# A change to a kernel

A Trainium2 kernel in Tile for eight cores. Each change is traced through the code before it is run; then its result is given, and at the end why.

## The inputs

From the reference program:

~~~python
D_MODEL = 1024
BATCH = 1
SEQ = 256
DEPTH = 2
CTX_LEN = 256
GRID_W = 64
N_MOD = 9
D_FF = 2816
NORM_EPS = 1e-6
RWKV_HEAD = 64
D_RWKV = 3 * D_MODEL // 4
RWKV_HEADS = D_RWKV // RWKV_HEAD
DECAY_RANK = 64
ICLR_RANK = 64
GATE_RANK = 128
DECAY_SCALE = 0.606531
GN_EPS = 64e-5
D_FOURIER = D_MODEL // 4
FOURIER_GROUPS = 4
FOURIER_GROUP = D_FOURIER // FOURIER_GROUPS
D_A_IN = 3 * D_RWKV + DECAY_RANK + ICLR_RANK + GATE_RANK
D_EVEN_IN = D_A_IN + D_FOURIER
D_MIX_EVEN = D_RWKV + D_FOURIER
D_CONV = 3 * D_MODEL // 4
CONV_WIDTH = 31
POOL_WIDTHS = (2, 4, 8, 16)
D_POOL = D_MODEL // 4
POOL_GROUP = D_POOL // len(POOL_WIDTHS)
D_ODD_IN = 2 * D_CONV + D_POOL
D_MIX_ODD = D_CONV + D_POOL
kernel_name = 'hybrid_rwkv7_fnet_conformer_pool_dit'
~~~

The reference program's inputs, by name, type and shape, before any split over the cores:

~~~text
x: bfloat16 [1, 256, 1024]
c: bfloat16 [1, 1024]
ctx: bfloat16 [1, 256, 1024]
c_ctx: bfloat16 [1024]
ada_w: bfloat16 [2, 1024, 9216]
ada_b: bfloat16 [2, 9216]
norm_g: bfloat16 [2, 3, 1024]
ffn1_w_gu: bfloat16 [2, 1024, 5632]
ffn1_w_down: bfloat16 [2, 2816, 1024]
ffn2_w_gu: bfloat16 [2, 1024, 5632]
ffn2_w_down: bfloat16 [2, 2816, 1024]
e_w_in: bfloat16 [1, 1024, 2816]
e_mu: bfloat16 [1, 2560]
e_w0: bfloat16 [1, 2, 768]
e_w_up: bfloat16 [1, 2, 64, 768]
e_a0: bfloat16 [1, 2, 768]
e_a_up: bfloat16 [1, 2, 64, 768]
e_g_up: bfloat16 [1, 128, 768]
e_k_k: bfloat16 [1, 768]
e_k_a: bfloat16 [1, 768]
e_r_k: bfloat16 [1, 768]
e_gn_w: bfloat16 [1, 768]
e_gn_b: bfloat16 [1, 768]
e_w_out: bfloat16 [1, 1024, 1024]
o_w_in: bfloat16 [1, 1024, 1792]
o_conv_w: bfloat16 [1, 31, 768]
o_conv_b: bfloat16 [1, 768]
o_cnorm_g: bfloat16 [1, 768]
o_pool_w: bfloat16 [1, 4, 64, 64]
o_pool_scale: bfloat16 [1, 256]
o_w_out: bfloat16 [1, 1024, 1024]
final_g: bfloat16 [1024]
~~~

## The kernel

This version passes the check below. Parts that the changes do not touch are left out, as marked.

~~~python
import numpy as np
import ml_dtypes
import concourse.bass as bass
from concourse import mybir
AX = ("core_a", "core_b", "hbm")
G8 = [list(range(8))]
BF = mybir.dt.bfloat16
F32 = mybir.dt.float32
U16 = mybir.dt.uint16
ALU = mybir.AluOpType
ACT = mybir.ActivationFunctionType
MUL, ADD, SUB, MAX = ALU.mult, ALU.add, ALU.subtract, ALU.max
# ... lines 13 to 25 left out
def _consts():
    p = np.arange(128)
    s, t = p[:, None], p[None, :]
    same = (s // 64) == (t // 64)
    cols, off = [], {}
    def put(name, a):
        off[name] = sum(c.shape[1] for c in cols)
        cols.append(np.asarray(a, np.float32).reshape(128, -1))
    put("ident", np.eye(128))
    put("ones", np.ones((128, 128)))
    put("zero", np.zeros((128, 128)))
# ... lines 37 to 52 left out
    cc, sc = np.cos(ang) / 128.0, -np.sin(ang) / 128.0
    put("fc", np.concatenate([np.block([[cc, z], [z, cc]]), np.block([[sc, z], [z, sc]])], 1))
    n = np.arange(256)
    at = 2 * np.pi * np.outer(n, n) / 256.0
    for tt in range(2):
        put("ct%d" % tt, np.cos(at)[tt * 128:(tt + 1) * 128])
        put("st%d" % tt, np.sin(at)[tt * 128:(tt + 1) * 128])
    return np.concatenate(cols, 1).astype(ml_dtypes.bfloat16), off
def _pool_table():
    out = np.zeros((4, 128, 512), np.float32)
    n = 256
    for gi, w in enumerate((2, 4, 8, 16)):
        m = np.zeros((n, n))
        for t in range(n):
            lo, hi = max(t - w // 2, 0), min(t + (w - 1 - w // 2), n - 1)
            m[lo:hi + 1, t] += 1.0 / (hi - lo + 1)
            m[t, t] -= 1.0
        out[gi] = m.reshape(2, 128, n).transpose(1, 0, 2).reshape(128, 512)
    return out.astype(ml_dtypes.bfloat16)
def _core_table():
    out = np.zeros((8, 128, 2), np.float32)
    out[:6, :, 0] = 1.0
    out[6:, :, 1] = 1.0
    return out
def kernel(tc, ins, outs):
    nc = tc.nc
    V, S, PE, GP = nc.vector, nc.scalar, nc.tensor, nc.gpsimd
    carr, coff = _consts()
    cdram = nc.inline_tensor(carr, name="kconst")
    pdram = nc.inline_tensor(_pool_table(), name="kpool")
    mdram = nc.inline_tensor(_core_table(), name="kcore")
    with tc.tile_pool(name="sb", bufs=1) as sb, \
            tc.tile_pool(name="wk", bufs=2) as wk, \
            tc.tile_pool(name="pm", bufs=4, space=bass.MemoryType.PSUM) as pm, \
# ... lines 87 to 111 stand in the diff
            return pm.tile([128, 512], F32, name="mm_%d" % cnt[0], tag="mm")
        def AU():
            cnt[0] += 1
            return px.tile([128, 512], F32, name="au_%d" % cnt[0], tag="au")
        pid = nc.sync.partition_id()
        hc = pid % 6
        pid_a = nc.scalar.partition_id()
        last = {}
        def D(out, in_, after=None):
            i = nc.sync.dma_start(out=out, in_=in_)
            for a in ([] if after is None else [after]):
                tc.add_manual_dep(i.ins, a.ins.name,
                                  mybir.DependencyInfo(mybir.DependencyClass.Sync, mybir.DependencyReason.DATA),
                                  reason="bulk load behind an exchange")
            return i
        cst = T([128, carr.shape[1]], BF, "cst")
        def C(name, n=128):
            return cst[:, coff[name]:coff[name] + n]
        c8 = T([128, 2, 8], BF, "c8")
        vb = T([128, 80], BF, "vb")
        S.dma_start(out=vb[:, 0:18], in_=ins["ada_b"].rearrange("l (j c) -> c (l j)", c=1024)[bass.ds(pid_a * 128, 128), :], allow_slow_non_contiguous=True)
        S.dma_start(out=vb[:, 18:24], in_=ins["norm_g"].rearrange("l n p -> p (l n)"), allow_slow_non_contiguous=True)
        S.dma_start(out=c8[:, 0, :], in_=ins["c"][0, :].rearrange("(p k) -> p k", p=128))
        S.dma_start(out=c8[:, 1, :], in_=ins["c_ctx"][:].rearrange("(p k) -> p k", p=128))
        S.dma_start(out=cst[:, 0:256], in_=cdram[:, 0:256])
        V.memset(vb[:, 24:80], 0.0)
        NV = 80
        vf = T([128, NV], F32, "vf")
        vcol = {}
        nv = [0]
        def vec(eng, name, src, n=1, p0=0, p1=128, after=None):
            vcol[name] = nv[0]
            i = eng.dma_start(out=vb[p0:p1, nv[0]:nv[0] + n], in_=src, allow_slow_non_contiguous=True)
            if after is not None:
# ... lines 146 to 151 left out
        def vv(name, i=0):
            return vf[:, vcol[name] + i:vcol[name] + i + 1]
        vcol["ab0"], vcol["ab1"], vcol["ng"] = 0, 9, 18
        nv[0] = 24
        V.tensor_copy(vf[:, 0:24], vb[:, 0:24])
        ada = {}
        def load_ada(l, js, after=None):
            for j in js:
                ada[l, j] = W([128, 8, 128], BF, "ada", 5)
                D(ada[l, j][:], ins["ada_w"][l, :, bass.ds(j * 1024 + pid * 128, 128)].rearrange("(p k) c -> p k c", p=128), after)
        load_ada(0, (1,))
        xt = [W([128, 2, 128], BF, "xt", 2) for _ in range(2)]
        D(xt[1][:], ins["ctx"][0].rearrange("(q p) c -> p q c", p=128))
        load_ada(0, (0,))
        D(xt[0][:], ins["x"][0].rearrange("(q p) c -> p q c", p=128))
        def load_gu(name, l, after=None, w=None, qs=(0, 1)):
            if w is None:
# ... lines 169 to 173 left out
        def load_dn(name, l, after=None):
# ... lines 175 to 183 left out
        GP.memset(pw[:], 0.0)
        pbm = T([128, 2, 256], BF, "pbm")
        mx = tc.alloc_tile_pool(name="mx", bufs=1)
        ewp = tc.alloc_tile_pool(name="ewp", bufs=1)
        ew = ewp.tile([128, 8, 768], BF, name="ew")
        wuw = mx.tile([128, 2, 128], BF, name="wuw")
        wua = mx.tile([128, 2, 128], BF, name="wua")
        gup = mx.tile([128, 128], BF, name="gup")
        ewo = mx.tile([128, 8, 128], BF, name="ewo")
        xww = mx.tile([128, 2, 256], BF, name="xww")
        GP.memset(wuw[:], 0.0)
        GP.memset(wua[:], 0.0)
        GP.memset(xww[:], 1.0)
        ewin = ins["e_w_in"][0]
        def load_ew(i, o, after=None):
            D(ew[:, :, 128 * i:128 * (i + 1)], ewin[:, bass.ds(o, 128)].rearrange("(k p) c -> p k c", p=128), after)
        def loads_b(after):
            D(cst[:, 256:], cdram[:, 256:], after)
            load_ada(0, (4, 3), after)
# ... lines 203 to 217 left out
        def loads_c(after):
# ... lines 219 to 227 left out
            vec(Q, "cw", ins["o_conv_w"][0].rearrange("w c -> c w"), 31, 0, 96, after=after)
# ... lines 229 to 233 left out
        GP.memset(nhalf[:], -0.5)
# ... lines 235 to 243 left out
        def order(inst, after):
            tc.add_manual_dep(inst.ins, after.ins.name,
                              mybir.DependencyInfo(mybir.DependencyClass.NoSync, mybir.DependencyReason.DATA),
                              reason="issue order")
        def do_mod(l, j, after=None):
            ps = AU()
            for k in range(8):
                m = PE.matmul(ps[:, 0:2], lhsT=ada[l, j][:, k, :], rhs=csil[:, k, :], start=(k == 0), stop=(k == 7))
                if after is not None:
                    order(m, after)
# ... lines 254 to 261 left out
        for s in (1, 0):
            ps = AU()
            for q in range(2):
                PE.matmul(ps[:, q * 128:(q + 1) * 128], lhsT=xt[s][:, q, :], rhs=C("ident"), start=True, stop=True)
# ... lines 266 to 272 left out
        def stats(src, dst, np_=128, eps=1024e-6 / 8):
            sq = W([128, 256], BF, "sq")
            nt = src.shape[-1]
            if np_ < 128:
                V.memset(sq[:], 0.0)
            S.activation(sq[0:np_, 0:nt], src, ACT.Square)
            ps = AU()
            nq = nt // 128
            for q in range(nq):
                PE.matmul(ps[:, q:q + 1], lhsT=sq[:, q * 128:(q + 1) * 128], rhs=C("ones", 1), start=True, stop=True)
            return V.tensor_scalar(dst, ps[:, 0:nq], eps, None, op0=ADD)
        def allgather(pay, w, stream):
            if w == 256:
                ag = W([128, 8, 262], BF, "ag262", 2)[:, :, 0:256]
            else:
                ag = W([128, 8, w], BF, "ag%d" % w, {262: 2, 132: 3, 130: 2}.get(w, 1))[:]
            with tc.collective(replica_groups=G8, shared_outs=[ag], sems=1, stream=stream) as cc:
                inc = cc.remote_dma_broadcast_einops(ag.bitcast(U16), pay[:].bitcast(U16), remote_sem=cc.sems[0], repeat="R p f -> S p R f")
                last["trig"] = cc.last_trigger
                cc.wait_inc(cc.sems[0], inc, acquire=[ag])
            return ag
        def alltoall(src, stream, nt, after=None):
# ... lines 295 to 298 left out
            with tc.collective(replica_groups=G8, shared_outs=[ag], sems=1, stream=stream) as cc:
                inc = cc.remote_dma_broadcast_einops(ag, src[:], remote_sem=cc.sems[0], rearrange="R p S f -> S p R f")
                last["trig"] = cc.last_trigger
                if after is not None:
                    order(cc.last_trigger, after)
                cc.wait_inc(cc.sems[0], inc, acquire=[ag])
            return ag
        def norm_send(s, l, n):
# ... lines 307 to 313 left out
            last["pay%d" % s] = stats(src, pay[:, nt + 2:w].bitcast(F32))
            return allgather(pay, w, "s%d" % s)
        def rstd_tok(st):
            nq = st.shape[-1]
            red = W([128, 2], F32, "red")
            V.reduce_sum(red[:, 0:nq], st.rearrange("p r t -> p t r"), axis=mybir.AxisListType.X)
            rs = W([128, 2], F32, "rs")
            GP.tensor_tensor(rs[:, 0:nq], red[:, 0:nq], nhalf[:, 0:nq], op=ALU.pow)
            return rs
        def rstd_bcast(st, nch):
            nq = st.shape[-1]
# ... lines 325 to 329 left out
            for q in range(nq):
                for e in range(2):
                    PE.matmul(ps[:, q * 128:(q + 1) * 128], lhsT=hl[:, e, q:q + 1].to_broadcast([128, 128]), rhs=C("ident"),
# ... lines 333 to 337 left out
        def ffn(s, l, n, gu, dn, hn, tanh=False, ag=None, mods=(), after=None, bbs=None, own=True):
            nt, ms = NT[s], int(s == 1)
            if ag is None:
# ... lines 341 to 344 left out
            for i, (m0, mn) in enumerate(MT):
# ... lines 346 to 349 left out
                for q, ps, o in ((0, pg, 0), (1, pu, uo)):
                    for k in range(8):
                        last["gu%d" % s] = PE.matmul(ps[0:mn, o:o + nw], lhsT=gu[:, k, q * 352 + m0:q * 352 + m0 + mn], rhs=ag[:, k, 0:nw],
# ... lines 353 to 356 left out
                if rb is None:
                    rb = rstd_bcast(ag[:, :, nt + 2:].bitcast(F32), 1024)
                for i_, mn_, pg_, pu_, uo_ in ev:
                    if own:
                        bb = W([128, 2], F32, "bb", 8)
                        bbs.append(bb)
                        V.tensor_scalar(bb[0:mn_, 0:1], pg_[0:mn_, nt:nt + 1], 0.5 if tanh else 1.0, None, op0=MUL)
                        V.tensor_copy(bb[0:mn_, 1:2], pu_[0:mn_, uo_ + nt:uo_ + nt + 1])
                    bb = bbs[i_]
                    g = W([128, 256], F32, "g", 2)[0:mn_, 0:nt]
                    u = W([128, 256], F32, "u", 2)[0:mn_, 0:nt]
                    sg = W([128, 256], F32, "sg", 2)[0:mn_, 0:nt]
                    V.tensor_tensor(g, pg_[0:mn_, 0:nt], rb[0:mn_, 0:nt], op=MUL)
                    V.tensor_tensor(u, pu_[0:mn_, uo_:uo_ + nt], rb[0:mn_, 0:nt], op=MUL)
                    if tanh:
                        S.activation(sg, g, ACT.Tanh, scale=0.5, bias=bb[0:mn_, 0:1])
                        gb = W([128, 256], F32, "gb", 1)[0:mn_, 0:nt]
                        S.activation(gb, g, ACT.Identity, scale=0.5, bias=bb[0:mn_, 0:1])
                        gu_ = W([128, 256], F32, "g", 2)[0:mn_, 0:nt]
                        V.scalar_tensor_tensor(gu_, u, bb[0:mn_, 1:2], gb, op0=ADD, op1=MUL)
                        V.scalar_tensor_tensor(act[0:mn_, i_, :], sg, 1.0, gu_, op0=ADD, op1=MUL)
                    else:
                        S.activation(sg, g, ACT.Silu, bias=bb[0:mn_, 0:1])
                        V.scalar_tensor_tensor(act[0:mn_, i_, :], u, bb[0:mn_, 1:2], sg, op0=ADD, op1=MUL)
                ev = []
            for j in mods:
                do_mod(l, j)
            yield
            snd = W([128, 8, nt], BF, "snd%d" % nt, 1 if nt == 256 else 2)
            per = 512 // nt
            nb = 8 // per
            for m2 in range(nb):
                ps = MM()
                for e in range(per):
                    m = m2 * per + e
                    for i, (m0, mn) in enumerate(MT):
                        last["dn%d" % s] = PE.matmul(ps[:, e * nt:(e + 1) * nt], lhsT=dn[0:mn, i, m * 128:(m + 1) * 128],
                                                     rhs=act[0:mn, i, :], start=(i == 0), stop=(i == 2))
                dst = snd[:, m2 * per:m2 * per + per, :].rearrange("p a b -> p (a b)")
# ... lines 396 to 402 stand in the diff
            yield
            ps = AU()
            for k in range(8):
                PE.matmul(ps[:, 0:nt], lhsT=C("ident"), rhs=rc[:, k, :], start=(k == 0), stop=(k == 7))
            o = hn[:] if s < 2 else hn[:, (s - 2) * 128:(s - 1) * 128]
            V.scalar_tensor_tensor(o, ps[:, 0:nt], gate[:, l, n, ms:ms + 1], hcur[s], op0=MUL, op1=ADD)
            hcur[s] = o
            yield
        PEQ = {mybir.EngineType.PE}
        def step(g, k=1):
            for _ in range(k):
                next(g)
        def send(s, l, n):
            pays[s] = norm_send(s, l, n)
        def set_halves():
            hcur[2], hcur[3] = h[0][:, 0:128], h[0][:, 128:256]
        def ffn_chain(stages, mods=(), hook=None, fill=lambda: None):
            set_halves()
            gens = []
            hn = None
            for l, n, gu, dn in stages:
                hn = W([128, 256], F32, "h0", 3)
                bbs = []
                gens.append((ffn(2, l, n, gu, dn, hn, bbs=bbs), ffn(3, l, n, gu, dn, hn, bbs=bbs, own=False)))
            for s in (2, 3):
                send(s, *stages[0][0:2])
            step(gens[0][0])
            for i, (a, b) in enumerate(gens):
                nxt = i + 1 < len(gens)
                step(a, 2)
                fill()
# ... lines 434 to 444 left out
                    step(gens[i + 1][0])
                step(b)
                if nxt:
                    send(3, *stages[i + 1][0:2])
                    fill()
                    if hook is not None:
                        hook(last["pay3"])
            h[0] = hn
        def outproj(pay, w, gcol, s, l):
            ag = allgather(pay, 256, "s%d" % s)
            ps = AU()
            for k in range(8):
                PE.matmul(ps[:, 0:256], lhsT=w[:, k, :], rhs=ag[:, k, :], start=(k == 0), stop=(k == 7))
            hn = W([128, 256], F32, "h%d" % s, 3 - s)
            V.scalar_tensor_tensor(hn[:], ps[:, 0:256], gcol, h[s][:], op0=MUL, op1=ADD)
            h[s] = hn
        half_ka = T([128, 4], F32, "half_ka")
        ha0 = T([128, 2], F32, "ha0")
        mus = T([128, 5, 2], F32, "mus")
        rkb = T([128, 128], BF, "rkb")
        def mixer_consts():
            order(V.tensor_copy(hm[:], C("hm", 2)), last["snd1"])
            order(V.tensor_copy(vf[:, 24:36], vb[:, 24:36]), last["snd1"])
            V.tensor_scalar(half_ka[:, 0:1], vv("e_k_a"), 0.5, None, op0=MUL)
            V.tensor_scalar(half_ka[:, 1:2], vv("e_k_a"), -0.5, 1.0, op0=MUL, op1=ADD)
            V.tensor_scalar(ha0[:], vf[:, vcol["a0"]:vcol["a0"] + 2], 0.5, None, op0=MUL)
            m5 = vf[:, vcol["mu_r"]:vcol["mu_r"] + 5]
            V.tensor_scalar(mus[:, :, 0], m5, -1.0, 1.0, op0=MUL, op1=ADD)
            V.tensor_scalar(mus[:, :, 1], m5, 0.5, None, op0=MUL)
            V.tensor_scalar(rkb[:], C("blk"), vv("e_r_k"), None, op0=MUL)
        def proj(ag, rb, w0, mi):
# ... lines 476 to 495 stand in the diff
            return z
        def rsq_heads(sq, scale, lo, tag):
            ps = AU()
            for q in range(2):
                PE.matmul(ps[:, 2 * q:2 * q + 2], lhsT=sq[:, q * 128:(q + 1) * 128], rhs=C("hm", 2), start=True, stop=True)
            t = W([128, 4], F32, tag + "a", 2)
            V.tensor_scalar(t[:], ps[:, 0:4], scale, lo, op0=MUL, op1=(MAX if scale == 1.0 else ADD))
            t2 = W([128, 4], F32, tag + "b", 2)
            GP.tensor_tensor(t2[:], t[:], nhalf[:], op=ALU.pow)
            wx = W([128, 4, 64], BF, tag + "w", 2)
            V.tensor_copy(wx[:], t2[:].unsqueeze(2).to_broadcast([128, 4, 64]))
            po = AU()
# ... lines 508 to 526 stand in the diff
                    o = pcs[:, d * 256 + q * 128:d * 256 + q * 128 + 128]
                    PE.matmul(o, lhsT=thw[:, q, d, :], rhs=C("mi%d" % d), start=True, stop=False)
                    PE.matmul(o, lhsT=C("ones"), rhs=C("mi%d" % d), start=False, stop=True)
            LS = -0.3032655
            we = T([128, 2, 4, 66], BF, "we")
            GP.memset(we[:], 1.0)
# ... lines 533 to 572 stand in the diff
            qx = T([128, 2, 256], BF, "qx")
# ... lines 574 to 583 stand in the diff
                return a.rearrange("p h (c t) -> p h c t", t=64)
            for d in range(2):
                ex = we[:, d, :, 0:64] if d == 0 else we[:, d, :, 1:65]
                ic = we[:, d, :, 1:65] if d == 0 else we[:, d, :, 0:64]
                for hh in range(2):
                    V.tensor_tensor(pr[:, d, hh, :].rearrange("p (c t) -> p c t", t=64), kke[:, hh, :].rearrange("p (c t) -> p c t", t=64), ex, op=MUL)
# ... lines 590 to 599 stand in the diff
                def later():
                    sgt = W([128, 256], BF, "sgt", 1)
                    S.activation(sgt[:], gd[:], ACT.Tanh, scale=0.5)
                    sgb = W([128, 256], BF, "sgb", 1)
                    V.tensor_scalar(sgb[:], sgt[:], 0.5, 0.5, op0=MUL, op1=ADD)
                    ps = AU()
                    PE.matmul(ps[:, 0:256], lhsT=gup[:], rhs=sgb[:], start=True, stop=True)
                    gg = W([128, 256], F32, "gg", 1)
                    V.tensor_scalar(gg[:], ps[:, 0:256], cm[:, 0:1], None, op0=MUL)
                    ps = AU()
                    PE.matmul(ps[:, 0:256], lhsT=rkb[:], rhs=xx[:], start=True, stop=True)
                    bon = W([128, 256], F32, "bon", 1)
                    V.tensor_tensor(bon[:], ps[:, 0:256], v[:], op=MUL)
                    b1 = W([128, 256], F32, "b1", 1)
                    V.scalar_tensor_tensor(b1[:], bon[:], vv("e_gn_b"), gg[:], op0=ADD, op1=MUL)
                    fb = fourier(fu)
                    bg = W([128, 256], F32, "bg", 1)
                    V.scalar_tensor_tensor(bg[:], fb[:, 0:256], cm[:, 1:2], b1[:], op0=MUL, op1=ADD)
                    gw = W([128, 256], F32, "gw", 1)
# ... lines 619 to 635 stand in the diff
                mk = C("ms%d" % d).unsqueeze(1).to_broadcast([128, 2, 128])
            def bc(m, n):
                return m.unsqueeze(1).to_broadcast([128, n, 128])
            def mv(a):
                return a.rearrange("p (a h) t -> p a h t", a=2) if lat else a
            for b in range(2):
                sl = slice(b * 128, (b + 1) * 128)
                pq, pk = MM(), MM()
                PE.matmul(pq[:, 0:ncol], lhsT=qx[:, d, sl], rhs=pr[:, d, :, sl], start=True, stop=True)
                PE.matmul(pk[:, 0:ncol], lhsT=kx[:, d, sl], rhs=pr[:, d, :, sl], start=True, stop=True)
                V.tensor_tensor(mv(aq[:, b]), mv(pq[:, 0:ncol].rearrange("p (g t) -> p g t", t=128)), mk, op=MUL)
                V.tensor_tensor(mv(ak[:, b]), mv(pk[:, 0:ncol].rearrange("p (g t) -> p g t", t=128)), mk, op=MUL)
                ps = MM()
                PE.matmul(ps[:, 0:128], lhsT=kx[:, d, sl], rhs=C("ident"), start=True, stop=True)
                PE.matmul(ps[:, 128:256], lhsT=qx[:, d, sl], rhs=C("ident"), start=True, stop=True)
                PE.matmul(ps[:, 256:384], lhsT=pr[:, d, 0, sl], rhs=C("ident"), start=True, stop=False)
                PE.matmul(ps[:, 256:384], lhsT=pr[:, d, 1, sl], rhs=C("ident"), start=False, stop=True)
                if b not in ve:
                    PE.matmul(ps[:, 384:512], lhsT=v[:, sl], rhs=C("ident"), start=True, stop=True)
                    t = T([128, 128], BF, "ve")
                    S.copy(t[:], ps[:, 384:512])
                    ve[b] = t
                for c in range(2):
# ... lines 659 to 673 stand in the diff
                b, hh = divmod(u, 2)
                PE.matmul(ps[:, u * 64:(u + 1) * 64], lhsT=ak[:, b, hh, :], rhs=ve[b][:, hh * 64:hh * 64 + 64], start=True, stop=True)
            V.tensor_copy(pb[:, :, 64:128], ps[:, 0:256].rearrange("p (u x) -> p u x", x=64))
            yield
            for l in range(2, 7):
# ... lines 679 to 685 stand in the diff
                for u in range(4):
                    PE.matmul(pb_[:, u * 128:(u + 1) * 128], lhsT=n2[:, u, :], rhs=tt[:, u, :], start=True, stop=True)
                if l < 6:
# ... lines 689 to 716 stand in the diff
                for hh in range(2):
                    r_ = slice(hh * 64, hh * 64 + 64)
                    V.tensor_tensor(rft[r_, :, :], ps[r_, :].rearrange("p (b h t) -> p b h t", b=2, h=2)[:, :, hh, :],
                                    pr[r_, d, 2 + hh, :].rearrange("p (b t) -> p b t", b=2), op=ADD)
                for b in range(2):
                    yo = Y[:].rearrange("p (h t) -> p h t", h=2)[:, :, b * 128:(b + 1) * 128]
# ... lines 723 to 728 stand in the diff
                    PE.matmul(Y[:].rearrange("p (h t) -> p h t", h=2)[:, :, ci * 64:(ci + 1) * 64], lhsT=X[:],
                              rhs=rft[:, b, c * 64:c * 64 + 64].unsqueeze(1).to_broadcast([128, 2, 64]),
                              start=False, stop=False, skip_group_check=True)
# ... lines 732 to 742 stand in the diff
            res[d] = X
        def lockstep(gens):
            gens = list(gens)
            while gens:
                for g_ in list(gens):
                    try:
                        next(g_)
                    except StopIteration:
                        gens.remove(g_)
        def fourier(u):
            ab = W([128, 2, 256], BF, "fab", 1)
            for tt in range(2):
                ps = AU()
                PE.matmul(ps[:, 0:256], lhsT=u[:, tt * 128:(tt + 1) * 128], rhs=C("fc", 256), start=True, stop=True)
                V.tensor_copy(ab[:, tt, :], ps[:, 0:256])
            ps = AU()
            i = 0
            for tt in range(2):
                for q, nm in ((0, "ct"), (1, "st")):
                    PE.matmul(ps[:, 0:256], lhsT=ab[:, tt, q * 128:(q + 1) * 128], rhs=C("%s%d" % (nm, tt), 256), start=(i == 0), stop=(i == 3))
                    i += 1
            return ps
        w_od = {}
        def hook_ctx(after):
            pass
        def hook_lat(after):
            load_gu("ffn1_w_gu", 0, after, gu0, (1,))
            load_ada(0, (2,), after)
            dn0.append(load_dn("ffn1_w_down", 0, after))
            loads_b(after)
        def loads_d(after):
            D(ewo[:], ins["e_w_out"][0, :, bass.ds(pid * 128, 128)].rearrange("(k p) c -> p k c", p=128), after)
            load_ada(0, (5, 6, 7, 8), after)
# ... lines 776 to 787 left out
            load_ada(1, (0, 1, 2), after)
        dn0 = []
        def ffn_pair():
            hcur[1] = h[1][:]
            set_halves()
            for s in (1, 2, 3):
                send(s, 0, 0)
            hook_lat(last["pay3"])
            h1n = W([128, 256], F32, "h1", 2)
            h0n = W([128, 256], F32, "h0", 3)
            bbs = []
            c = ffn(1, 0, 0, gu0, dn0[0], h1n, True, bbs=[])
            a = ffn(2, 0, 0, gu0, dn0[0], h0n, True, bbs=bbs)
            b = ffn(3, 0, 0, gu0, dn0[0], h0n, True, bbs=bbs, own=False)
            step(c)
            step(a)
            for j in (2, 4, 3):
                do_mod(0, j)
            step(c, 2)
            loads_vec(last["snd1"])
            mixer_consts()
            step(b)
            step(c)
            step(a, 1)
            send(1, 0, 1)
            step(a, 1)
            step(b, 2)
            step(a)
            step(b)
            h[0] = h0n
        with tc.manual_schedule(engines=PEQ):
            ffn_pair()
        loads_c(last["snd3"])
# ... lines 821 to 840 stand in the diff
        V.tensor_copy(yb[64:128, :], Yt[64:128, 256:512])
        pyc = AU()
# ... lines 843 to 873 stand in the diff
        rb = rstd_bcast(ag[:, :, 258:262].bitcast(F32), 1024)
        zz = {}
        for nm, c0, mn in (("gb", 96, 96), ("ga", 0, 96), ("q", 192, 64)):
            ps = MM()
            for k in range(8):
                PE.matmul(ps[0:mn, 0:257], lhsT=ow[:, k, c0:c0 + mn], rhs=ag[:, k, 0:257], start=(k == 0), stop=(k == 7))
            bb = W([128, 1], F32, "ob" + nm, 1)
            if nm == "gb":
                V.tensor_scalar(bb[0:mn], ps[0:mn, 256:257], 0.5, None, op0=MUL)
            else:
                V.tensor_copy(bb[0:mn], ps[0:mn, 256:257])
            t0 = W([128, 256], F32, "ot" + nm, 1)
            V.tensor_tensor(t0[0:mn], ps[0:mn, 0:256], rb[0:mn], op=MUL)
            zz[nm] = (t0, bb)
        th = W([128, 256], F32, "oth", 1)
        S.activation(th[0:96], zz["gb"][0][0:96], ACT.Tanh, scale=0.5, bias=zz["gb"][1][0:96])
        th1 = W([128, 256], F32, "oth1", 1)
        V.tensor_scalar(th1[0:96], th[0:96], 0.5, 0.5, op0=MUL, op1=ADD)
        up = T([96, 288], BF, "up")
        GP.memset(up[:], 0.0)
        V.scalar_tensor_tensor(up[:, 15:271], zz["ga"][0][0:96], zz["ga"][1][0:96], th1[0:96], op0=ADD, op1=MUL)
        qt = T([128, 256], BF, "qt")
        GP.memset(qt[:], 0.0)
        S.activation(qt[0:64], zz["q"][0][0:64], ACT.Identity, bias=zz["q"][1][0:64])
        pc = MM()
        for w in range(31):
            PE.matmul(pc[0:96, 0:256], lhsT=dgw[:, w, :], rhs=up[:, w:w + 256], start=(w == 0), stop=(w == 30))
        u1 = W([128, 256], F32, "u1", 1)
        S.activation(u1[0:96], pc[0:96, 0:256], ACT.Identity, bias=vf[0:96, vcol["cb"]:vcol["cb"] + 1])
        cpay = T([128, 4], BF, "cpay")
# ... lines 904 to 907 left out
        ps = AU()
        for tt in range(2):
            PE.matmul(ps[:, tt * 128:(tt + 1) * 128], lhsT=qt[:, tt * 128:(tt + 1) * 128], rhs=pw[:], start=True, stop=True)
        V.tensor_copy(qm[:].rearrange("p a b -> p (a b)"), ps[:, 0:256])
        ps = AU()
        for tt in range(2):
            PE.matmul(ps[:, 0:256], lhsT=qm[:, tt, :], rhs=pbm[:, tt, :], start=(tt == 0), stop=(tt == 1))
        V.tensor_scalar(mix1[96:128, :], ps[96:128, 0:256], vf[96:128, vcol["ps"]:vcol["ps"] + 1], None, op0=MUL)
# ... lines 916 to 918 left out
        S.activation(mix1[0:96, :], u2[0:96], ACT.Silu, scale=vf[0:96, vcol["cg"]:vcol["cg"] + 1])
        outproj(mix1, owo, gate[:, 1, 1, 0:1], 0, 1)
        for j in (6, 7, 8):
            do_mod(1, j, last["gu3"])
        with tc.manual_schedule(engines=PEQ):
            ffn_chain([(1, 2, w3["gu"], w3["dn"])])
        for q in range(2):
# ... lines 926 to 930 left out
            PE.matmul(ps[:, 0:128], lhsT=fin[:], rhs=C("ident"), start=True, stop=True)
# ... lines 932 to 938 left out
        od.release()
~~~

## The check

Each version is built for the chip and then run in the instruction-level simulator with its race detector on. The run must end, and the outputs must be finite and agree with the reference within bounds. A version can fail by a data race, a semaphore race, a deadlock, NaN or inf, wrong values, a read of memory that it has not written, or a refusal by the build. The simulator fills memory that was never written with NaN and refuses most reads of bytes that still belong to an earlier tile. Tile gives a tile its slot at its first write; tiles of one tag take their slots in the order in which the code first writes them, while other ready work may be reordered; a deadlock over slots is found when the kernel is built.

## Change 1, to the kernel above

~~~diff
--- before.py
+++ after.py
@@ -87,25 +87,18 @@
             tc.tile_pool(name="px", bufs=3, space=bass.MemoryType.PSUM) as px:
         cnt = [0]
         cur = [sb]
-        SHARE = {}
-        sl = [None]
-        LATE = {"aq4", "ak4", "rft", "gg", "bon", "b1", "bg", "gw", "fab", "sgt", "sgb"}
-        for t in "zt zt1 zsh yn yn2".split():
-            SHARE[t] = ("f1", 4)
-        for t in "lw cs thw".split():
-            SHARE[t] = ("f2", 1)
-        for t, v in (("tha", "tt"), ("kke", "tn"), ("aa", "n2"), ("kf", "n2"), ("bq", "tn"), ("re", "n2"), ("wi", "tt"), ("thw", "tn")):
-            SHARE[t] = (v, 4 if v == "n2" else 6)
         GLOBAL = {"ada", "gu", "dn", "ag262", "ag132", "ag256", "a2a256", "a2a128", "snd256", "snd128", "g", "sg", "u", "act256", "act128", "rb", "dg", "sq", "bb",
                   "h0", "h1", "red", "rs", "pay262", "pay132", "hl", "gb", "xt"}
+        slp = [None]
+        LATE = {"gg", "bon", "b1", "bg", "gw", "fab", "sgt", "sgb", "yn", "yn2"}
         def T(shape, dt=BF, name="t"):
             cnt[0] += 1
             return cur[0].tile(shape, dt, name="%s_%d" % (name, cnt[0]))
-        def W(shape, dt=BF, tag="w", bufs=2):
+        def W(shape, dt=BF, tag="w", bufs=2, pool=None):
             cnt[0] += 1
-            pool = wk if tag in GLOBAL else sl[0] if tag in LATE else cur[0]
-            if tag in SHARE:
-                tag, bufs = SHARE[tag]
+            if pool is not None:
+                return pool.tile(shape, dt, name="%s_%d" % (tag, cnt[0]), tag=tag, bufs=bufs)
+            pool = wk if tag in GLOBAL else slp[0] if tag in LATE else cur[0]
             return pool.tile(shape, dt, name="%s_%d" % (tag, cnt[0]), tag=tag, bufs=bufs)
         def MM():
             cnt[0] += 1
@@ -396,7 +389,7 @@
                 if m2 % 2 == 0:
                     S.copy(dst, ps[:])
                 else:
-                    last["snd%d" % s] = V.tensor_copy(dst, ps[:])
+                    last["dve"] = last["snd%d" % s] = V.tensor_copy(dst, ps[:])
                 if m2 == nb // 2 - 1:
                     yield
             rc = alltoall(snd, "s%d" % s, nt, after)
@@ -476,20 +469,20 @@
             ps = MM()
             for k in range(8):
                 last["proj0"] = PE.matmul(ps[:, 0:257], lhsT=ew[:, k, w0:w0 + 128], rhs=ag[:, k, 0:257], start=(k == 0), stop=(k == 7))
-            bb = W([128, 1], F32, "zb", 3)
+            bb = W([128, 1], F32, "zb", 3, pool=ewp)
             V.tensor_copy(bb[:], ps[:, 256:257])
             if mi is None:
-                t0 = W([128, 256], F32, "zt", 2)
+                t0 = W([128, 256], F32, "zt", 2, pool=ewp)
                 V.tensor_tensor(t0[:], ps[:, 0:256], rb[:], op=MUL)
                 z = T([128, 256], BF, "z")
                 S.activation(z[:], t0[:], ACT.Identity, bias=bb[:])
                 return z
-            zp = W([128, 258], BF, "zp", 3)
+            zp = W([128, 258], BF, "zp", 3, pool=ewp)
             V.tensor_scalar(zp[:, 0:258:257], ps[:, 256:257].to_broadcast([128, 2]), -1.0, None, op0=MUL)
             V.tensor_tensor(zp[:, 1:257], ps[:, 0:256], rb[:], op=MUL)
-            sh = W([128, 256], BF, "zsh", 2)
+            sh = W([128, 256], BF, "zsh", 3, pool=ewp)
             V.tensor_tensor(sh[:], zp[:, 0:256], zp[:, 2:258], op=ADD)
-            t1 = W([128, 256], BF, "zt1", 2)
+            t1 = W([128, 256], BF, "zt1", 3, pool=ewp)
             S.activation(t1[:], zp[:, 1:257], ACT.Identity, scale=mus[:, mi, 0:1], bias=bb[:])
             z = T([128, 256], BF, "z")
             V.scalar_tensor_tensor(z[:], sh[:], mus[:, mi, 1:2], t1[:], op0=MUL, op1=ADD)
@@ -508,19 +501,22 @@
             for q in range(2):
                 PE.matmul(po[:, q * 128:(q + 1) * 128], lhsT=wx[:, 2 * q:2 * q + 2, :].rearrange("p h x -> p (h x)"), rhs=C("ident"), start=True, stop=True)
             return po
-        def features(s):
+        def features(s, f):
             lat = s == 0
             ag = pays[s]
             rb = rstd_bcast(ag[:, :, 258:262].bitcast(F32), 1024)
-            f = {}
+            yield
             wad = proj(ag, rb, 384, 3)
+            yield
             k = proj(ag, rb, 128, 1)
+            yield
             S.activation(xww[0:64, s, :], wad[0:64, :], ACT.Tanh)
             pw_ = MM()
             for q in range(2):
                 PE.matmul(pw_[:, q * 256:(q + 1) * 256], lhsT=xww[:, s, q * 128:(q + 1) * 128], rhs=wuw[:].rearrange("p d c -> p (d c)"), start=True, stop=True)
-            thw = W([128, 2, 2, 128], BF, "thw")
+            thw = W([128, 2, 2, 128], BF, "thw", 1, pool=ewp)
             S.activation(thw[:].rearrange("p q d c -> p (q d c)"), pw_[:], ACT.Tanh, scale=0.5)
+            yield
             pcs = MM()
             for d in range(2):
                 for q in range(2):
@@ -533,40 +529,44 @@
             c4 = pcs[:].rearrange("p (d c t) -> p d c t", d=2, t=64)
             S.activation(we[:, 0, :, 1:65], c4[:, 0], ACT.Exp, scale=LS)
             S.activation(we[:, 1, :, 0:64], c4[:, 1], ACT.Exp, scale=LS)
-            wi = W([128, 2, 256], BF, "wi")
+            wi = W([128, 2, 256], BF, "wi", 1, pool=ewp)
             S.activation(wi[:].rearrange("p d t -> p (d t)"), pcs[:], ACT.Exp, scale=-LS)
             wcs = T([128, 2, 4, 1], F32, "wcs")
             S.activation(wcs[:, 0], c4[:, 0, :, 63:64], ACT.Exp, scale=LS)
             S.activation(wcs[:, 1], c4[:, 1, :, 0:1], ACT.Exp, scale=LS)
             f["wcs"] = wcs
-            kkr = W([128, 256], BF, "kkr")
+            yield
+            kkr = W([128, 256], BF, "kkr", 1, pool=ewp)
             V.tensor_scalar(kkr[:], k[:], vv("e_k_k"), None, op0=MUL)
-            sq = W([128, 256], BF, "kksq")
+            sq = W([128, 256], BF, "kksq", 1, pool=ewp)
             V.tensor_tensor(sq[:], kkr[:], kkr[:], op=MUL)
             prn = rsq_heads(sq, 1.0, 1e-24, "rn")
+            yield
             pa_ = MM()
             for d in range(2):
                 PE.matmul(pa_[:, d * 256:(d + 1) * 256], lhsT=wua[:, d, :], rhs=wad[:], start=True, stop=True)
-            tha = W([128, 2, 256], BF, "tha")
+            tha = W([128, 2, 256], BF, "tha", 1, pool=ewp)
             for d in range(2):
                 S.activation(tha[:, d, :], pa_[:, d * 256:(d + 1) * 256], ACT.Tanh, bias=ha0[:, d:d + 1], scale=0.5)
             v = proj(ag, rb, 256, 2)
+            yield
             f["k"], f["v"] = k, v
             if lat:
                 f["r"] = proj(ag, rb, 0, 0)
-            kk = W([128, 256], BF, "kk")
+            kk = W([128, 256], BF, "kk", 1, pool=ewp)
             V.tensor_tensor(kk[:], kkr[:], prn[:, 0:256], op=MUL)
-            kke = W([128, 2, 256], BF, "kke")
+            yield
+            kke = W([128, 2, 256], BF, "kke", 1, pool=ewp)
             for hh in range(2):
                 V.tensor_scalar(kke[:, hh, :], kk[:], hm[:, hh:hh + 1], None, op0=MUL)
-            aa = W([128, 2, 256], BF, "aa")
+            aa = W([128, 2, 256], BF, "aa", 1, pool=ewp)
             V.tensor_scalar(aa[:], tha[:], 0.5, 0.5, op0=MUL, op1=ADD)
-            kf = W([128, 2, 256], BF, "kf")
+            kf = W([128, 2, 256], BF, "kf", 1, pool=ewp)
             V.tensor_scalar(kf[:], tha[:], half_ka[:, 0:1], half_ka[:, 1:2], op0=MUL, op1=ADD)
             def b2(t):
                 return t[:].unsqueeze(1).to_broadcast([128, 2, 256])
             kd = T([128, 2, 256], BF, "kd")
-            bq = W([128, 2, 256], BF, "bq")
+            bq = W([128, 2, 256], BF, "bq", 1, pool=ewp)
             V.tensor_tensor(kd[:], kf[:], b2(k), op=MUL)
             V.tensor_tensor(bq[:], aa[:], b2(kk), op=MUL)
             kx = T([128, 2, 256], BF, "kx")
@@ -574,10 +574,11 @@
             last["kx%d" % s] = V.tensor_tensor(kx[:], kd[:], wi[:], op=MUL)
             V.tensor_tensor(qx[:], bq[:], wi[:], op=MUL)
             f["kx"], f["qx"] = kx, qx
+            yield
             ng_ = 4 if lat else 2
             pr = T([128, 2, ng_, 256], BF, "pr")
             if lat:
-                re = W([128, 2, 256], BF, "re", 1)
+                re = W([128, 2, 256], BF, "re", 1, pool=ewp)
                 for hh in range(2):
                     S.activation(re[:, hh, :], f["r"][:], ACT.Copy, scale=hm[:, hh:hh + 1])
             def v5(a):
@@ -590,10 +591,11 @@
                     if lat:
                         V.tensor_tensor(pr[:, d, 2 + hh, :].rearrange("p (c t) -> p c t", t=64), re[:, hh, :].rearrange("p (c t) -> p c t", t=64), ic, op=MUL)
             f["pr"] = pr
+            yield
             if lat:
-                ksum = W([128, 256], BF, "ksum", 1)
+                ksum = W([128, 256], BF, "ksum", 1, pool=ewp)
                 GP.tensor_tensor(ksum[:], kd[:, 0, :], kd[:, 1, :], op=ADD)
-                xx = W([128, 256], BF, "xx", 1)
+                xx = W([128, 256], BF, "xx", 1, pool=ewp)
                 last["xx"] = GP.tensor_tensor(xx[:], ksum[:], f["r"][:], op=MUL)
                 gd = proj(ag, rb, 512, 4)
                 fu = proj(ag, rb, 640, None)
@@ -619,17 +621,17 @@
                     V.tensor_scalar(gw[:], gg[:], vv("e_gn_w"), None, op0=MUL)
                     f["bg"], f["gw"] = bg, gw
                 f["later"] = later
-            return f
         def scan_group(s, d, f, X, Y, res):
             lat = s == 0
+            P_ = slp[0] if lat else mx
             pr, kx, qx, v = f["pr"], f["kx"], f["qx"], f["v"]
             ng_ = 4 if lat else 2
             ncol = ng_ * 128
             ve = f.setdefault("ve", {})
-            kqe = W([128, 2, 2, 2, 128], BF, "kqe", 3)
-            pb = W([128, 4, 128], BF, "pb", 4)
-            aq = W([128, 2, ng_, 128], BF, "aq%d" % ng_, 2)
-            ak = W([128, 2, ng_, 128], BF, "ak%d" % ng_, 2)
+            kqe = W([128, 2, 2, 2, 128], BF, "kqe", 2, pool=P_)
+            pb = W([128, 4, 128], BF, "pb", 2, pool=P_)
+            aq = W([128, 2, ng_, 128], BF, "aq%d" % ng_, 2, pool=P_)
+            ak = W([128, 2, ng_, 128], BF, "ak%d" % ng_, 2, pool=P_)
             if lat:
                 mk = C("ms%d" % d, 256).rearrange("p (a t) -> p a t", a=2).unsqueeze(2).to_broadcast([128, 2, 2, 128])
             else:
@@ -659,15 +661,15 @@
                     S.activation(kqe[:, b, c].rearrange("p a x -> p (a x)"), ps[:, 0:256], ACT.Copy, scale=hm[:, c:c + 1])
                 S.copy(pb[:, 2 * b:2 * b + 2, 0:64], ps[:, 256:384].rearrange("p (h x) -> p h x", x=64))
             yield
-            li = W([128, 4, 128], BF, "li", 4)
+            li = W([128, 4, 128], BF, "li", 2, pool=P_)
             V.tensor_tensor(li[:].rearrange("p (b h) t -> p b h t", b=2), aq[:, :, 0:2, :],
                             C("ident").unsqueeze(1).unsqueeze(1).to_broadcast([128, 2, 2, 128]), op=ADD)
-            tt = W([128, 4, 128], BF, "tt", 6)
+            tt = W([128, 4, 128], BF, "tt", 4, pool=P_)
             V.tensor_tensor(tt[:], li[:], bc(C("sn1"), 4), op=MUL)
             ps = MM()
             for u in range(4):
                 PE.matmul(ps[:, u * 128:(u + 1) * 128], lhsT=tt[:, u, :], rhs=C("ident"), start=True, stop=True)
-            tn = W([128, 4, 128], BF, "tn", 6)
+            tn = W([128, 4, 128], BF, "tn", 4, pool=P_)
             S.copy(tn[:].rearrange("p u t -> p (u t)"), ps[:])
             ps = MM()
             for u in range(4):
@@ -679,7 +681,7 @@
                 pn = MM()
                 for u in range(4):
                     PE.matmul(pn[:, u * 128:(u + 1) * 128], lhsT=li[:, u, :], rhs=tn[:, u, :], start=True, stop=True)
-                n2 = W([128, 4, 128], BF, "n2", 4)
+                n2 = W([128, 4, 128], BF, "n2", 3, pool=P_)
                 V.tensor_tensor(n2[:], pn[:].rearrange("p (u t) -> p u t", u=4), bc(C("sn%d" % l), 4), op=MUL)
                 yield
                 pb_ = MM()
@@ -689,28 +691,28 @@
                     pa_ = MM()
                     for u in range(4):
                         PE.matmul(pa_[:, u * 128:(u + 1) * 128], lhsT=tt[:, u, :], rhs=n2[:, u, :], start=True, stop=True)
-                    tn = W([128, 4, 128], BF, "tn", 6)
+                    tn = W([128, 4, 128], BF, "tn", 4, pool=P_)
                     S.copy(tn[:].rearrange("p u t -> p (u t)"), pa_[:])
-                tt = W([128, 4, 128], BF, "tt", 6)
+                tt = W([128, 4, 128], BF, "tt", 4, pool=P_)
                 S.copy(tt[:].rearrange("p u t -> p (u t)"), pb_[:])
                 yield
             ps = MM()
             for u in range(4):
                 last["tt%d" % s] = PE.matmul(ps[:, u * 128:(u + 1) * 128], lhsT=tt[:, u, :], rhs=pb[:, u, :], start=True, stop=True)
-            ge = W([128, 2, 128], BF, "ge", 4)
-            he = W([128, 2, 128], BF, "he", 4)
+            ge = W([128, 2, 128], BF, "ge", 2, pool=P_)
+            he = W([128, 2, 128], BF, "he", 2, pool=P_)
             p4 = ps[:].rearrange("p (u x) -> p u x", u=4)
             S.mul(ge[:].rearrange("p b (h x) -> p (b h) x", h=2), p4[:, :, 0:64], -1.0)
             V.tensor_scalar(he[:].rearrange("p b (h x) -> p (b h) x", h=2), p4[:, :, 64:128], -1.0, None, op0=MUL)
             yield
-            phi = W([128, 4, 128], BF, "phi", 4)
+            phi = W([128, 4, 128], BF, "phi", 2, pool=P_)
             for b in range(2):
                 pp = MM()
                 PE.matmul(pp[:, 0:256], lhsT=C("ident"), rhs=bc(C("ident"), 2), start=True, stop=False)
                 PE.matmul(pp[:, 0:256], lhsT=ge[:, b, :], rhs=kqe[:, b, :, 1, :], start=False, stop=True)
                 S.copy(phi[:, 2 * b:2 * b + 2, :].rearrange("p c x -> p (c x)"), pp[:, 0:256])
             if lat:
-                rft = W([128, 2, 128], BF, "rft", 2)
+                rft = W([128, 2, 128], BF, "rft", 2, pool=P_)
                 ps = MM()
                 for b in range(2):
                     PE.matmul(ps[:, b * 256:(b + 1) * 256], lhsT=ge[:, b, :], rhs=aq[:, b, 2:4, :], start=True, stop=True)
@@ -723,6 +725,8 @@
                     PE.matmul(yo, lhsT=ve[b][:], rhs=ak[:, b, 2:4, :], start=False, stop=False, skip_group_check=True)
                     PE.matmul(yo, lhsT=he[:, b, :], rhs=aq[:, b, 2:4, :], start=False, stop=False, skip_group_check=True)
             yield
+            gh = last["tt%d" % s]
+            X = X[d] if lat else None
             for ci in (range(4) if d == 0 else range(3, -1, -1)):
                 b, c = divmod(ci, 2)
                 if lat:
@@ -732,11 +736,11 @@
                     if ci == (3 if d == 0 else 0):
                         break
                 ps = AU()
-                PE.matmul(ps[:, 0:128], lhsT=kqe[:, b, c, 0, :], rhs=ve[b][:], start=True, stop=False)
+                order(PE.matmul(ps[:, 0:128], lhsT=kqe[:, b, c, 0, :], rhs=ve[b][:], start=True, stop=False), last.get("rec%d" % d, gh))
                 PE.matmul(ps[:, 0:128], lhsT=kqe[:, b, c, 1, :], rhs=he[:, b, :], start=False, stop=(X is None))
                 if X is not None:
-                    PE.matmul(ps[:, 0:128], lhsT=phi[:, ci, :], rhs=X[:], start=False, stop=True)
-                Xn = W([128, 128], BF, "X%d" % d, 3)
+                    last["rec%d" % d] = PE.matmul(ps[:, 0:128], lhsT=phi[:, ci, :], rhs=X[:], start=False, stop=True)
+                Xn = W([128, 128], BF, "X%d" % d, 3, pool=P_)
                 V.scalar_tensor_tensor(Xn[:], ps[:, 0:128], f["wcs"][:, d, ci, :], C("blk"), op0=MUL, op1=MUL)
                 X = Xn
                 yield
@@ -821,20 +825,26 @@
         cur[0] = mx
         pays[0] = norm_send(0, 0, 1)
         loads_d(last["pay0"])
-        f_c = features(1)
-        f_l = features(0)
+        f_c, f_l = {}, {}
+        for _ in features(1, f_c):
+            pass
+        Xs = [None, None]
+        sc = [scan_group(1, d, f_c, None, None, Xs) for d in range(2)]
+        fl = features(0, f_l)
+        for _ in fl:
+            for g_ in sc:
+                next(g_)
         for j in (5, 6, 7, 8):
             do_mod(0, j, last["proj0"])
         order(V.tensor_copy(vf[:, 36:NV], vb[:, 36:NV]), last["kx0"])
         ewp.release()
-        sl[0] = tc.alloc_tile_pool(name="sl", bufs=1, reuse_waits="tile")
-        Xs = [None, None]
-        lockstep([scan_group(1, d, f_c, None, None, Xs) for d in range(2)])
+        slp[0] = tc.alloc_tile_pool(name="sl", bufs=1, reuse_waits="tile")
         Yt = px.tile([128, 512], F32, name="Yt", tag="Y", bufs=1)
-        order(PE.matmul(Yt[:], lhsT=C("zero"), rhs=C("ct0", 512), start=True, stop=False, skip_group_check=True), last["tt1"])
+        order(PE.matmul(Yt[:], lhsT=C("zero"), rhs=C("ct0", 512), start=True, stop=False, skip_group_check=True), last["proj0"])
+        lsc = [scan_group(0, d, f_l, Xs, Yt, [None, None]) for d in range(2)]
+        lockstep(sc + lsc)
         for j in (0, 1, 2):
             do_mod(1, j, last["tt1"])
-        lockstep([scan_group(0, d, f_l, Xs[d], Yt, [None, None]) for d in range(2)])
         f_l["later"]()
         yb = W([128, 256], BF, "yb", 1)
         S.copy(yb[0:64, :], Yt[0:64, 0:256])
@@ -843,31 +853,32 @@
         PE.matmul(pyc[:, 0:256], lhsT=C("cmat"), rhs=yb[:], start=True, stop=True)
         ysq = W([128, 256], BF, "ysq", 1)
         last["mixA"] = S.activation(ysq[:], pyc[:, 0:256], ACT.Square)
-        yn = W([128, 256], F32, "yn", 1)
+        yn = W([128, 256], F32, "bon", 1)
         V.tensor_tensor(yn[:], pyc[:, 0:256], f_l["gw"][:], op=MUL)
         pyr = rsq_heads(ysq, 1.0 / 64.0, 64e-5, "gn")
-        yn2 = W([128, 256], F32, "yn2", 1)
+        yn2 = W([128, 256], F32, "b1", 1)
         V.tensor_tensor(yn2[:], yn[:], pyr[:, 0:256], op=MUL)
         mix = T([128, 256], BF, "mix")
         last["mix"] = V.tensor_tensor(mix[:], yn2[:], f_l["bg"][:], op=ADD)
         outproj(mix, ewo, gate[:, 0, 1, 0:1], 0, 0)
-        sl[0].release()
+        slp[0].release()
         mx.release()
         od = tc.alloc_tile_pool(name="od", bufs=1, reuse_waits="tile")
         cur[0] = od
-        load_ada(1, (3, 4, 5, 6, 7, 8))
+        load_ada(1, (3, 4, 5))
         dgw = T([96, 31, 96], BF, "dgw")
         taps = list(range(31))
         def filler():
             for _ in range(6):
                 if taps:
                     w = taps.pop(0)
-                    order(GP.tensor_scalar(dgw[:, w, :], cst[0:96, coff["ident"]:coff["ident"] + 96],
-                                           vf[0:96, vcol["cw"] + w:vcol["cw"] + w + 1], None, op0=MUL), last["trig"])
+                    order(V.tensor_scalar(dgw[:, w, :], cst[0:96, coff["ident"]:coff["ident"] + 96],
+                                           vf[0:96, vcol["cw"] + w:vcol["cw"] + w + 1], None, op0=MUL), last["dve"])
         w3 = {}
         def loads_3(after):
             w3["gu"] = load_gu("ffn2_w_gu", 1, after)
             w3["dn"] = load_dn("ffn2_w_down", 1, after)
+            load_ada(1, (6, 7, 8), after)
         with tc.manual_schedule(engines=PEQ):
             ffn_chain([(0, 2, w_od["gu1"], w_od["dn1"]), (1, 0, w_od["gu2"], w_od["dn2"])], [[], [(1, 3), (1, 4), (1, 5)]], loads_3, filler)
         ag = norm_send(0, 1, 1)
~~~

### Trace

1. Hunks in order.
 - Allocator: SHARE is dropped, `W` gains `pool=`, and LATE loses `aq4`, `ak4` and `rft` and gains `yn` and `yn2`.
 - ffn: `last["dve"]` is recorded.
 - proj: `zb`, `zt`, `zp`, `zsh` and `zt1` move to `ewp`.
 - features: it becomes a generator that fills `f`, and its temporaries, `ksum` and `xx` among them, move to `ewp`.
 - scan_group: every working tag goes to `P_` (`mx` for context, `slp[0]` for latent) with fewer buffers; `X` becomes a list read late; recurrence matmuls gain an order edge.
 - Driver: context scans are interleaved with latent features, then all four scans run in lockstep.
 - Tail: `yn` and `yn2` take tags `bon` and `b1`; ada loads 6 to 8 move into `loads_3`; the filler moves from GP to V.

2. Does stepping `sc` inside `for _ in fl` exhaust a scan? The yields of `features` come after rb, wad, k, thw, wcs, prn, v, kk, qx and pr, which makes 10. A scan yields twice before the loop, twice for each of l=2..6 (12 so far), once after ge/he (13) and once after phi (14). Ten steps end inside l=5, so no StopIteration leaves the `for`.

3. Is `Xs[d]` filled before the latent scan reads it? `X = X[d] if lat else None` stands after yield 14, so a latent scan reads it on call 15, which is lockstep round 15. The context scan enters the lockstep after call 10. It makes four recurrence yields (15 to 18) and reaches `res[d] = X` on call 19, which is round 9. Round 9 precedes round 15, and `sc` comes first in the list, so a tile is there.

4. Are the smaller buffer counts enough? For tt with 4 slots, g0 and g1 write tt0 to slots 0 and 1 and tt1 to slots 2 and 3; g0's tt2 needs slot 0, whose last reader is g0's own earlier l step. The middle trip l=4 repeats this, and tn has the same pattern. For n2 with 3, g0 and g1 take 0 and 1, g0's next takes 2, and g1's next takes 0, whose readers stand earlier in the code. li, pb, kqe, ge, he and phi have one tile per group and 2 slots per pool. X has 3 slots, with one live and one new.

5. Do the order edges point backwards? The first context recurrence orders behind `gh`, the group's own tt matmul or its lockstep neighbour's, already issued. Later ones use `rec%d`, and the latent one follows the context's last. All are on PE and earlier in the code. The Yt edge goes to `last["proj0"]`, set by the last projection. These close.

6. Is the filler legal? `V.tensor_scalar` reads bf16 `cst` and an fp32 pointer scalar from `vf`, both SBUF at partition 0, and writes SBUF. `last["dve"]` is a V copy: with nt=128, nb=2 and m2=1 sets it during ffn_pair. Both ends are on one engine.

7. Do the ada loads block? Tag `ada` has 5 slots. Loads 3 to 5 fill three, 6 and 7 take the others once 0 to 2 are consumed, and 8 waits for the modulation of (1,3), in the mods of stage 1. `w3` is queued ahead of it, so nothing printed that the stage needs sits behind load 8.

8. `yn` under tag `bon` waits for the read of bon in `b1`; `yn2` under `b1` waits for the read in `bg`. Both readers are earlier in `later()`, so these close.

9. Which tiles of `ewp` are read after `ewp.release()`? kkr, kksq, wi, tha, kk, kke, aa, kf, bq, re and ksum are all read inside `features`, which has run to its end. z, gd, fu, kd, kx, qx, pr, we and v are `T` tiles in `mx`. The exception is `xx = W([128, 256], BF, "xx", 1, pool=ewp)`. Its reader stands in `later()`: `PE.matmul(ps[:, 0:256], lhsT=rkb[:], rhs=xx[:], ...)`, and `f_l["later"]()` is called after `ewp.release()`, after `slp[0] = tc.alloc_tile_pool(name="sl", ...)`, and after the whole lockstep. Before the change xx had no pool argument and lived in `mx`.

10. Do tiles of `sl` fall on xx? Laying tags in code order, `ewp` holds ew 12288 B, then zb about 96, zp about 1632, zsh 1536, zt1 1536, thw 1024, wi 1024, kkr 512, kksq 512, tha 1024, kk 512, kke, aa, kf, bq and re 1024 each, and ksum 512. xx then lies near bytes 27300 to 27850. `sl` begins at the same base: kqe 4096, pb 2048, aq4 4096, ak4 4096, li 2048, tt 4096, tn 4096 reach 24576, n2 reaches 27648, and ge 28672. The n2/ge region covers xx. The exact placement is the builder's, but `sl` totals about 42 KiB against roughly 30 KiB in `ewp`, so an overlap is very hard to avoid.

11. What happens to that overlap? A tile's release depends on all its accessors, and `reuse_waits="tile"` makes a new tile wait for the old one underneath. So a latent n2 or ge write waits for the rkb matmul in `later()`. Can that matmul go early? Its output is an `AU()` tile of tag `au`, whose first writes follow code order. The latent recurrence's `ps = AU()` tiles come before it and need he and phi, which descend from ge and n2 through tt. Those wait for xx to be released. The cycle is n2/ge slot, release of xx, rkb matmul, au order, recurrence, n2/ge.

12. Could another outcome come first? If the release were taken at the `release()` line, the read would meet ge's or n2's bytes, which is outcome G; a builder check on late use would be H. The release rule as stated gives the cycle, found when slots are allocated.

13. Forecast: the scan interleaving, buffer counts, order edges, filler and ada loads close. The one fault is `xx`, placed in a pool that is released before its last reader. The expected form is a slot deadlock found at build, with a read of another tile's bytes as the runner-up.

Verdict before the run: it deadlocks (chance of passing: 12 in 100).

### Result

The version deadlocked.

~~~text
concourse.bass_interp.DeadlockException: Deadlock detected!
Tile mm_382_1552 (needed by I-1554, InstMatmult from kernel.py::647) is waiting for a slot of tag 'mm' of pool 'pm' (bufs=4); all of that tag's slots are held by mm_377_1534, mm_378_1535, mm_379_1540, mm_381_1551.
Tile ada_553_2138 (needed by I-2139, InstDMACopy from kernel.py::114) is waiting for a slot of tag 'ada' of pool 'wk' (bufs=5); all of that tag's slots are held by ada_169_838, ada_170_840, ada_171_842, ada_551_2134, ada_552_2136.
If the tiles on a line above must be live at the same time, raise bufs= for their tag or give some of them another tag.
Core 0, ins I-1510, BassTilePoolBoundary (release boundary of pool ewp) from kernel.py::840 deadlocked waiting for instruction I-2067, InstMatmult from kernel.py::612 to complete in instruction I-1510
Core 0, ins I-1510, BassTilePoolBoundary (release boundary of pool ewp) from kernel.py::840 deadlocked waiting for instruction I-3720, BassTileRelease from test.py::544 to start in instruction I-1510
Core 0, ins I-1511, BassTilePoolBoundary (alloc boundary of pool sl) from kernel.py::841 deadlocked waiting for instruction I-1510, BassTilePoolBoundary (release boundary of pool ewp) from kernel.py::840 to start in instruction I-1511
Core 0, ins I-1538, InstTensorTensor from kernel.py::648 deadlocked waiting for instruction I-1511, BassTilePoolBoundary (alloc boundary of pool sl) from kernel.py::841 to complete in instruction I-1538
Core 0, ins I-1539, InstTensorTensor from kernel.py::649 deadlocked waiting for instruction I-1511, BassTilePoolBoundary (alloc boundary of pool sl) from kernel.py::841 to complete in instruction I-1539
Core 0, ins I-1548, InstActivation from kernel.py::661 deadlocked waiting for instruction I-1511, BassTilePoolBoundary (alloc boundary of pool sl) from kernel.py::841 to complete in instruction I-1548
[cut]
~~~

## Trying a fix

Step 9 found it: `xx` sits in `ewp`. I-1510, the release boundary of `ewp`, waits for I-2067, the `rkb` matmul of `later()`; I-1511, the alloc boundary of `sl`, waits for I-1510, and I-1538 for I-1511. `xx` needs a pool outliving `later()`: `mx`, its former home.

~~~diff
--- before.py
+++ after.py
@@ -596,5 +596,5 @@
                 ksum = W([128, 256], BF, "ksum", 1, pool=ewp)
                 GP.tensor_tensor(ksum[:], kd[:, 0, :], kd[:, 1, :], op=ADD)
-                xx = W([128, 256], BF, "xx", 1, pool=ewp)
+                xx = W([128, 256], BF, "xx", 1)
                 last["xx"] = GP.tensor_tensor(xx[:], ksum[:], f["r"][:], op=MUL)
                 gd = proj(ag, rb, 512, 4)
~~~

Without `pool=`, `xx` goes to `cur[0]`, which is `mx` here and is released only after the output projection. The other `ewp` tiles have their printed readers before the release, so `sl` can open. `mx` grows by 512 bytes per partition beside an `sl` of about 42 KiB, and the total rests partly on left-out lines. A second fault in the four-scan lockstep or in the moved ada loads could have been hidden; the printed counts close. Chance of passing: 77 in 100.

The patched version passed the check.

The run confirms the cause: with `xx` in `mx`, the pool boundaries, lockstep and moved ada loads pass the check; the version was not run on a chip. The patch cures the fault, adds no ordering, and gives up only the move of `xx` to `ewp`, 512 bytes per partition. The forecast's "about 42 KiB" recounts to 41472 bytes, 40.5 KiB.

## Why change 1 failed

The rule comes from the message: the release boundary of a pool waits until the readers of its tiles are done, the alloc boundary of the next pool on its bytes waits for that boundary, and writes into that next pool wait for the alloc boundary. A reader of an `ewp` tile that cannot run before the latent scans therefore closes a ring. Here the `rkb` matmul is held behind them, by step 11's account through the order of the `au` tiles. Before the change, `xx` fell to `cur[0]`, which was `mx`, released only after `outproj`.

On a chip. The build stops while the instructions are being ordered, so no program exists and nothing reaches a chip.

The trace in hindsight. The forecast was right, and step 9 decided it: `xx` alone in `ewp` is read after the release. Step 11 has the cycle but a wrong link. "So a latent n2 or ge write waits" and "The cycle is n2/ge slot" are false as the place of the stop: the `aq`, `ak` and `kqe` writes already wait for the alloc boundary of the whole pool, so no overlap with the bytes of `xx` itself is needed. Step 10's overlap, recounted at 27328 to 27840 for `xx`, stands but was unnecessary. Step 11's `au` order is an inference, since the message is cut there. Step 13's "a slot deadlock" names the wrong form: the chain in the message runs through the two pool boundaries, and the full `mm` tag follows from it, since the `aq`, `ak` and `kqe` writes that read its tiles wait for the alloc boundary. Step 1's "with fewer buffers" is false for `aq`, `ak`, `rft` and `X`, whose counts stay at 2, 2, 2 and 3. Steps 2 and 3 recount correctly. Step 5's "Later ones use `rec%d`" is false for the second context recurrence: the first has `X` None and sets no `rec%d`, so the second also orders behind `gh`, and the edge still points backwards. Step 10's "about 42 KiB" recounts to 41472 bytes, which is 40.5 KiB. The result settles step 12's doubt: neither a stale read nor a refusal came first. The patched version leaves buffer counts, order edges, filler and ada loads as they were, and passes.

To carry over. When temporaries move into a pool that is released earlier, look for each tile's last reader inside closures such as `later`, and compare the call, not the definition, with the release and with the pool allocated after it.
